# Edge encoding rebuilt as packed fp8 bit features, with the code table, feature load order, result permutation and fallback keys remapped to match

A Trainium2 kernel in Tile, reviewed for correctness before it was run.

## The reference

~~~python
import numpy as np
def setup_inputs():
    N, E, D = 512, 65536, 1024
    return {
        "features": np.random.randn(N, D).astype(np.float32),
        "src": np.random.randint(0, N, size=(E,)).astype(np.int64),
        "dst": np.random.randint(0, N, size=(E,)).astype(np.int64),
        "w": np.random.randn(D, D).astype(np.float32),
    }
def reference(features, src, dst, w):
    N, D = features.shape
    src_feat = features[src]
    msg = src_feat @ w
    out = np.zeros((N, D), dtype=np.float32)
    np.add.at(out, dst, msg)
    return out.astype(np.float32)
import numpy as _np_drawn
_drawn = setup_inputs
def setup_inputs():
    _np_drawn.random.seed(125018694)
    return _drawn()
~~~

## The kernel before

This version passed the check below.

~~~python
from contextlib import ExitStack
import concourse.bass as bass
import concourse.tile as tile
from concourse import bass_utils, mybir
from concourse._compat import with_exitstack
from concourse.masks import make_identity
F32 = mybir.dt.float32
F16 = mybir.dt.float16
BF16 = mybir.dt.bfloat16
F8 = mybir.dt.float8e5
F8E4 = mybir.dt.float8e4
I32 = mybir.dt.int32
I16 = mybir.dt.int16
Alu = mybir.AluOpType
Act = mybir.ActivationFunctionType
DR = mybir.MatmulPerfMode.DoubleRow
P = 128
N = 512
D = 1024
E = 65536
NT = E // P
NS = N // P
ND = D // P
LANES = 4
KR = 32
KU = 29
HALVES = 2
HR = P // HALVES
BK = 4
BT = HALVES * BK
NB = NT // BT
NG = NT // LANES
WD, WS = 64, 32
NW = WS + WD
FAR = -(2.0 ** 32)
CHUNKS = (32, 64, 96, 160, 160)
def count_in_full(ctx, tc, sb, ring, psum, raw, f_sb, w_sb, out):
    nc = tc.nc
    ident = sb.tile([P, P], F16, name="ident")
    make_identity(nc, ident[:])
    ft_sb = sb.tile([P, ND, NS, P], F16, name="ft_sb")
    h_sb = sb.tile([P, NS, D], F16, name="h_sb")
    for i in range(NS):
        ps = psum.tile([P, ND, P], F16, name="ft_ps", tag="bank")
        for m in range(ND):
            nc.tensor.transpose(ps[:, m, :], f_sb[:, i, m * P : (m + 1) * P], ident[:])
        nc.vector.tensor_copy(ft_sb[:, :, i, :], ps[:])
        for h in range(2):
            ps = psum.tile([P, 512], F32, name="h_ps", tag="bank")
            for m in range(ND):
                nc.tensor.matmul(
                    ps[:], ft_sb[:, m, i, :], w_sb[:, m, h * 512 : (h + 1) * 512], start=(m == 0), stop=(m == ND - 1)
                )
            nc.vector.tensor_copy(h_sb[:, i, h * 512 : (h + 1) * 512], ps[:])
    keys = sb.tile([P, 2, NT], I16, name="keys")
    low = sb.tile([P, NT], I16, name="low")
    nc.vector.tensor_copy(keys[:, 1, :], raw[:, 0, :, 0])
    nc.vector.tensor_copy(low[:], raw[:, 1, :, 0])
    nc.vector.tensor_scalar(keys[:, 0, :], low[:], 384, None, op0=Alu.bitwise_and)
    nc.vector.tensor_scalar(low[:], low[:], 127, None, op0=Alu.bitwise_and)
    half = sb.tile([P, 2, NT], I16, name="half")
    nc.vector.tensor_scalar(half[:, 0, :], low[:], 1, None, op0=Alu.logical_shift_right)
    nc.vector.tensor_scalar(half[:, 1, :], low[:], 1, 6, op0=Alu.bitwise_and, op1=Alu.logical_shift_left)
    for a in range(2):
        nc.vector.tensor_tensor(keys[:, 0, :], keys[:, 0, :], half[:, a, :], op=Alu.add)
    W = 4
    wide = sb.tile([P, N], I16, name="wide")
    nc.gpsimd.iota(wide[:], pattern=[[1, N]], base=0, channel_multiplier=0)
    zero = sb.tile([P, N], BF16, name="zero")
    nc.vector.memset(zero[:], 0.0)
    full = [psum.tile([P, N], F32, name=f"full{i}", tag="bank") for i in range(NS)]
    for i in range(NS):
        nc.tensor.matmul(full[i][:], zero[:, 0:P], zero[:], start=True, stop=False, skip_group_check=True)
    key = sb.tile([P, 2, W], I16, name="key")
    hot = sb.tile([P, 2, W, N], BF16, name="hot")
    with tc.For_i(0, NT, W) as t:
        nc.vector.tensor_copy(key[:, 0, :], keys[:, 0, bass.ds(t, W)])
        nc.vector.tensor_copy(key[:, 1, :], keys[:, 1, bass.ds(t, W)])
        for a in range(2):
            nc.vector.tensor_tensor(
                hot[:, a],
                wide[:].unsqueeze(1).broadcast_to([P, W, N]),
                key[:, a].unsqueeze(2).broadcast_to([P, W, N]),
                op=Alu.is_equal,
            )
        for u in range(W):
            for i in range(NS):
                nc.tensor.matmul(
                    full[i][:], hot[:, 0, u, i * P : (i + 1) * P], hot[:, 1, u, :],
                    start=False, stop=False, skip_group_check=True,
                )
    whole = sb.tile([P, N], I32, name="whole")
    part = sb.tile([P, N], I32, name="part")
    c16 = sb.tile([P, 2, NS, N], F16, name="c16")
    for i in range(NS):
        nc.tensor.matmul(full[i][:], zero[:, 0:P], zero[:], start=False, stop=True, skip_group_check=True)
        nc.vector.tensor_copy(whole[:], full[i][:])
        nc.vector.tensor_scalar(part[:], whole[:], 255, None, op0=Alu.bitwise_and)
        nc.vector.tensor_copy(c16[:, 0, i, :], part[:])
        nc.vector.tensor_scalar(part[:], whole[:], 8, None, op0=Alu.logical_shift_right)
        nc.vector.tensor_copy(c16[:, 1, i, :], part[:])
    for b in range(NS):
        o_sb = ring.tile([P, D], F32, name="o_full", tag="o_full", bufs=1)
        for h in range(2):
            ps = [psum.tile([P, 512], F32, name=f"part_ps{a}", tag="bank") for a in range(2)]
            for a in range(2):
                for i in range(NS):
                    nc.tensor.matmul(
                        ps[a][:], c16[:, a, i, b * P : (b + 1) * P], h_sb[:, i, h * 512 : (h + 1) * 512],
                        start=(i == 0), stop=(i == NS - 1),
                    )
            o = o_sb[:, h * 512 : (h + 1) * 512]
            nc.vector.tensor_copy(o, ps[0][:])
            nc.vector.scalar_tensor_tensor(o, ps[1][:], 256.0, o, op0=Alu.mult, op1=Alu.add)
        nc.sync.dma_start(out[b * P : (b + 1) * P, :], o_sb[:])
@with_exitstack
def kernel_body(
    ctx: ExitStack,
    tc: tile.TileContext,
    features: bass.AP,
    src: bass.AP,
    dst: bass.AP,
    w: bass.AP,
    out: bass.AP,
):
    nc = tc.nc
    sb = ctx.enter_context(tc.tile_pool(name="sb", bufs=1))
    ring = ctx.enter_context(tc.tile_pool(name="ring", bufs=4))
    acc = ctx.enter_context(tc.tile_pool(name="acc", bufs=1, space=bass.MemoryType.PSUM))
    psum = ctx.enter_context(tc.tile_pool(name="psum", bufs=6, space=bass.MemoryType.PSUM))
    def bank(name, dtype=F32, cols=512):
        return psum.tile([P, cols], dtype, name=name, tag="bank")
    order = ExitStack()
    order.enter_context(tc.manual_schedule())
    v = nc.vector
    raw = sb.tile([P, 2, NT, 4], I16, name="raw")
    src_v = src.rearrange("(p j) -> p j", p=P)
    dst_v = dst.rearrange("(p j) -> p j", p=P)
    for lo, hi in ((0, 32), (32, 128), (128, NT)):
        nc.sync.dma_start(raw[:, 0, lo:hi], dst_v[:, lo:hi].bitcast(I16))
        (nc.scalar if lo == 0 else nc.sync).dma_start(raw[:, 1, lo:hi], src_v[:, lo:hi].bitcast(I16))
    f_sb = sb.tile([P, NS, D], F16, name="f_sb")
    w_sb = sb.tile([P, ND, D], F16, name="w_sb")
    def load_f(a):
        nc.gpsimd.dma_start(
            f_sb[64 * a : 64 * a + 64], features.rearrange("(i q a) d -> a q i d", i=NS, a=2)[a]
        )
    def load_w(h):
        nc.gpsimd.dma_start(
            w_sb[:, 4 * h : 4 * h + 4, :],
            w[512 * h : 512 * h + 512, :].rearrange("(m p) d -> p m d", p=P),
        )
    row = sb.tile([P, 1], I16, name="row")
    nc.gpsimd.iota(row[:], pattern=[[0, 1]], base=0, channel_multiplier=1)
    codes = sb.tile([P, 3, KR], BF16, name="codes")
    nc.gpsimd.memset(codes[:], 0.0)
    for k in range(4):
        nc.gpsimd.memset(codes[:, 0:2, 24 + k : 25 + k], 116.0 * 256.0 ** k)
    nc.gpsimd.memset(codes[:, 2, 28:29], 1.0)
    even = sb.tile([P, 2], F32, name="even")
    nc.gpsimd.memset(even[:], 0.0)
    for l in range(LANES):
        nc.gpsimd.memset(even[KR * l : KR * l + KR, l % 2 : l % 2 + 1], 1.0)
    ones = sb.tile([P, 1], F32, name="ones")
    nc.gpsimd.memset(ones[:], 1.0)
    feats = [sb.tile([P, max(CHUNKS) // BK, KR, BK], BF16, name=f"feat{a}") for a in range(2)]
    blank = sb.tile([P, P], BF16, name="blank")
    v.memset(blank[:], 0.0)
    for a in range(2):
        nc.scalar.copy(
            feats[a][:, :, KU:KR, :].rearrange("p g r t -> p g (r t)"),
            blank[:, 0:1].unsqueeze(2).broadcast_to([P, max(CHUNKS) // BK, BK * (KR - KU)]),
        )
    junk = bank("junk")
    def warm(n):
        for _ in range(n):
            nc.tensor.matmul(
                junk[:], blank[:], blank[:].unsqueeze(1).broadcast_to([P, 4, P]), start=True, stop=True
            )
    wkey = sb.tile([P, 3, 3], I16, name="wkey")
    code_t = sb.tile([P, NW], BF16, name="code_t")
    code_2 = sb.tile([P, 2, NW], BF16, name="code_2")
    for j, m in ((0, 3), (1, 3), (2, 1)):
        v.tensor_scalar(
            wkey[:, :, j], row[:].broadcast_to([P, 3]), 2 * j, m, op0=Alu.logical_shift_right, op1=Alu.bitwise_and
        )
    v.tensor_scalar(wkey[:, 1, 2:3], wkey[:, 1, 2:3], 2.0, None, op0=Alu.add)
    for k in range(4):
        for o, g in ((codes[:, 0:2, k : k + 17 : 8], slice(0, 2)), (codes[:, 2, 4 + k : 21 + k : 8], 2)):
            v.tensor_scalar(o, wkey[:, g], float(k), FAR, op0=Alu.not_equal, op1=Alu.mult)
    v.transpose(code_t[:], codes[:].rearrange("p g r -> p (g r)"))
    for a in range(2):
        v.tensor_scalar(code_2[:, a, :], code_t[:], even[:, a : a + 1], None, op0=Alu.mult)
    warm(8)
    x16 = sb.tile([P, 2, NT], I16, name="x16")
    odd = sb.tile([P, NT], I16, name="odd")
    field = sb.tile([P, NT], I16, name="field")
    byte = sb.tile([P, NT], BF16, name="byte")
    todo = []
    ready = [0]
    credit = [0.0]
    def do():
        op, ns, z = todo.pop(0)
        op()
        credit[0] -= ns
        ready[0] = z or ready[0]
    def spend(ns):
        credit[0] += ns
        while todo and credit[0] >= todo[0][1]:
            do()
    def need(z):
        while ready[0] < z:
            do()
            credit[0] = max(credit[0], 0.0)
    def then(op, n, rate, z=None):
        todo.append((op, 70 + n * rate, z))
    def bits(o, x, sh, m, n):
        then(lambda: v.tensor_scalar(o, x, sh, m, op0=Alu.logical_shift_right, op1=Alu.bitwise_and), n, 0.26)
    def mac(o, a, s, b, n):
        then(lambda: v.scalar_tensor_tensor(o, a, s, b, op0=Alu.mult, op1=Alu.add), n, 1.04)
    dig = sb.tile([P, 4, 2, NT], I16, name="dig")
    rows = sb.tile([P, NG, P], BF16, name="rows")
    def prep(a, lo, n):
        c = slice(lo, lo + n)
        z = (lo + n) // BK
        feat = feats[a % 2][:, 0 : n // BK]
        def by4(x):
            return x.rearrange("p (g t) -> p g t", t=BK)
        def hot4(k, on_act=False):
            o = feat[:, :, k : k + 25 : 4, :].rearrange("p g j t -> p j g t")
            d = dig[:].rearrange("p j a c -> p (j a) c")[:, 0:7, c].rearrange("p j (g t) -> p j g t", t=BK)
            if on_act:
                then(lambda: nc.scalar.activation(o, d, Act.Relu, scale=-1.0, bias=1.0), 0, 0.0)
            else:
                then(lambda: v.tensor_scalar(o, d, float(k), None, op0=Alu.is_equal), 7 * n, 0.26)
        then(lambda: v.tensor_copy(x16[:, :, c], raw[:, :, c, 0]), 2 * n, 1.04)
        x, xd, xs = x16[:, :, c], x16[:, 0, c], x16[:, 1, c]
        bits(dig[:, 0, :, c], x, 3, 3, 2 * n)
        bits(dig[:, 1, :, c], x, 5, 3, 2 * n)
        bits(dig[:, 2, 0, c], xd, 7, 3, n)
        bits(dig[:, 2, 1, c], xs, 0, 1, n)
        bits(dig[:, 3, :, c], x, 1, 3, 2 * n)
        bits(field[:, c], xs, 7, 3, n)
        bits(odd[:, c], xd, 0, 1, n)
        hot4(0, on_act=a == 0)
        mac(field[:, c], odd[:, c], 4.0, field[:, c], n)
        hot4(1)
        then(lambda: v.tensor_scalar(byte[:, c], field[:, c], 12.0, 4.0, op0=Alu.mult, op1=Alu.add), n, 0.26)
        hot4(2)
        mac(feat.bitcast(I16)[:, :, 28, :], by4(dig[:, 3, 1, c]), 1024.0, by4(byte[:].bitcast(I16)[:, c]), n)
        hot4(3)
        def turn(g0, g1):
            then(lambda: v.transpose(
                rows[:, g0:g1, :].rearrange("p g e -> p (g e)").bitcast(I32),
                feat[:, g0 - lo // BK : g1 - lo // BK].rearrange("p g r t -> p (g r t)").bitcast(I32)
                .rearrange("p (g r t) -> p g t r", r=KR, t=2),
            ), 16 * 4 * (g1 - g0), 1.04, g1)
        step = 4 if a == 0 else 8
        for g0 in range(lo // BK, z, step):
            turn(g0, min(g0 + step, z))
    hot = [None] * NB
    def score(b):
        ps = [psum.tile([P, BK, NW], F32, name=f"score{a}", tag="bank", padded_shape=[P, BK, 128]) for a in range(HALVES)]
        for k in range(0, BK, 2):
            for a in range(HALVES):
                r = slice(HR * a, HR * a + HR)
                nc.tensor.matmul(
                    ps[a][:, k : k + 2, :], rows[r, (b * BK + k) // 2, :], code_2[r], start=True, stop=True
                )
        return ps
    def clip(b, ps):
        hot[b] = [ring.tile([P, BK, NW], I32, name=f"hot{a}", tag="hot", bufs=16) for a in range(HALVES)]
        for a in range(HALVES):
            if (b >= 10 and b % 2 == 1 and a == 1):
                v.tensor_scalar(hot[b][a][:], ps[a][:], 0.0, None, op0=Alu.max)
            else:
                nc.scalar.activation(hot[b][a][:], ps[a][:], Act.Relu)
        spend((700 if b < 12 else 400))
    cnt = [acc.tile([P, 256], F32, name=f"cnt{a}", tag=f"cnt{a}", padded_shape=[P, 512]) for a in range(HALVES)]
    def count(b):
        for t in range(HALVES):
            o8 = hot[b][t][:].rearrange("p k w -> p (k w)").bitcast(F8).rearrange("p (k c) -> p k c", k=BK)
            for k in range(0, BK, 2):
                for a in range(HALVES):
                    r = slice(HR * a, HR * a + HR)
                    nc.tensor.matmul(
                        cnt[a][:],
                        o8[r, k : k + 2, 4 * WD : 4 * NW],
                        o8[r, k : k + 2, 0 : 4 * WD],
                        start=(b == 0 and t == 0 and k == 0),
                        stop=(b == NB - 1 and t == HALVES - 1 and k == BK - 2),
                        perf_mode=DR,
                    )
    for a, n in enumerate(CHUNKS):
        prep(a, sum(CHUNKS[:a]), n)
    def before(b):
        return [c for c in range(NB) if min(c + (2 if c < 4 else 3), NB) == b]
    for b in range(NB + 1):
        for c in before(b):
            count(c)
        if b == NB:
            break
        need((b + 1) * BT // LANES)
        clip(b, score(b))
        warm((1 if b < 4 else 0))
        if b == 28:
            go = sb.tile([1, 1], I16, name="go")
            nc.gpsimd.tensor_copy(go[:], x16[0:1, 0, ready[0] * BK - 1 : ready[0] * BK])
            load_f(0)
            load_f(1)
            load_w(0)
            load_w(1)
    v_i = sb.tile([P, 256], I32, name="v_i")
    dig_i = sb.tile([P, 2, NS, 256], I32, name="dig_i")
    sums = sb.tile([P, 3], F32, name="sums")
    spare = sb.tile([P, NS * 256], BF16, name="spare")
    def digit(j, i, c=slice(0, 256)):
        k = 3 * i + 12 * j
        if k == 21:
            v.tensor_scalar(dig_i[:, j, i, c], v_i[:, c], k, None, op0=Alu.logical_shift_right)
        else:
            v.tensor_scalar(dig_i[:, j, i, c], v_i[:, c], k, 7, op0=Alu.logical_shift_right, op1=Alu.bitwise_and)
    part = [sb.tile([P, P], F32, name=f"part{h}") for h in range(2)]
    half = (slice(0, P), slice(P, 256))
    for h, c in enumerate(half):
        nc.scalar.copy(part[h][:], cnt[0][:, c])
    for h, c in enumerate(half):
        v.tensor_tensor(v_i[:, c], part[h][:], cnt[1][:, c], op=Alu.add)
        digit(0, 0, c)
    digit(0, 1)
    whole = sb.tile([P, 256], F32, name="whole_f")
    for h, c in enumerate(half):
        v.tensor_tensor(whole[:, c], part[h][:], cnt[1][:, c], op=Alu.add)
    for i in range(2, NS):
        digit(0, i)
    for i in range(NS):
        digit(1, i)
    v.tensor_reduce(sums[:, 2:3], whole[:], axis=mybir.AxisListType.X, op=Alu.max)
    v.tensor_scalar(sums[:, 2:3], sums[:, 2:3], 2.0**24, 2.0**20, op0=Alu.is_ge, op1=Alu.mult)
    at_ps = [bank(f"at{m}") for m in range(ND - 2)]
    at_ps += [acc.tile([P, 512], F32, name=f"at_last{a}", tag=f"cnt{a}") for a in range(2)]
    at_sb = sb.tile([P, ND, 2, 256], F16, name="at_sb")
    for j in range(2):
        c = slice(256 * j, 256 * j + 256)
        for i in range(NS):
            parts = [(m, 0, 256) for m in range(ND)]
            if i == j == 0:
                parts = [(m, lo, lo + P) for lo in (0, P) for m in range(ND - 2)] + parts[-2:]
            for m, lo, hi in parts:
                nc.tensor.matmul(
                    at_ps[m][:, 256 * j + lo : 256 * j + hi], f_sb[:, i, m * P : (m + 1) * P],
                    dig_i[:, j, i, lo:hi].bitcast(F8E4)[:, 0::4],
                    start=(i == j == lo == 0), stop=(i == NS - 1), skip_group_check=True,
                )
        for m in range(ND):
            if m % 2:
                v.tensor_scalar(at_sb[:, m, j, :], at_ps[m][:, c], 2.0**9, None, op0=Alu.mult)
            else:
                nc.scalar.activation(at_sb[:, m, j, :], at_ps[m][:, c], Act.Copy, scale=2.0**9)
        nc.scalar.activation(
            spare[:], dig_i[:, j].rearrange("p i c -> p (i c)"), Act.Copy, accum_out=sums[:, j : j + 1]
        )
    out_v = out.rearrange("(b p two) d -> two b p d", p=P, two=2)
    flag = sb.tile([1, 1], I32, name="flag")
    rs = sb.tile([P, 1], F32, name="rs")
    for n, (j, b) in enumerate(((0, 0), (0, 1), (1, 0), (1, 1))):
        for lo, hi in ((0, 512), (512, 1024)) if n < 3 else ((0, 512), (512, 768), (768, 896), (896, 1024)):
            ps = psum.tile([P, hi - lo], F32, name="o_ps", tag="bank", padded_shape=[P, 512])
            for m in range(ND):
                nc.tensor.matmul(
                    ps[:], at_sb[:, m, j, b * P : (b + 1) * P], w_sb[:, m, lo:hi], start=(m == 0), stop=(m == ND - 1)
                )
            o_sb = ring.tile([P, hi - lo], F32, name="o_sb", tag="o_sb", bufs=6, padded_shape=[P, 512])
            on_act = lo in (0, 768)
            (nc.scalar.copy if on_act else v.tensor_copy)(o_sb[:], ps[:])
            (nc.scalar if lo == 768 else nc.sync).dma_start(out_v[j, b, :, lo:hi], o_sb[:])
        if n == 0:
            v.tensor_reduce(rs[:], sums[:], axis=mybir.AxisListType.X, op=Alu.add)
        if n == 1:
            tot_ps = psum.tile([1, 1], F32, name="tot_ps", tag="bank", padded_shape=[P, 512])
            nc.tensor.matmul(tot_ps[:], rs[:], ones[:], start=True, stop=True)
            v.tensor_scalar(flag[:], tot_ps[:], float(E), None, op0=Alu.not_equal)
    order.close()
    over = nc.values_load(flag[0:1, 0:1], min_val=0, max_val=1)
    with tc.If(over > 0):
        count_in_full(ctx, tc, sb, ring, psum, raw, f_sb, w_sb, out)
_INS = ['features', 'src', 'dst', 'w']
_OUTS = [((512, 1024), 'float32')]
def kernel(**inputs):
    import numpy as _np
    import concourse.bacc as _bacc
    import concourse.tile as _tile
    from concourse import mybir as _mybir
    from concourse.bass_utils import run_bass_kernel_spmd as _run
    nc = _bacc.Bacc("TRN2", target_bir_lowering=False, num_devices=1)
    arrays, args = {}, []
    for name in _INS:
        a = _np.ascontiguousarray(inputs[name])
        if a.dtype.kind in "iu":
            a = a.astype(_np.int64)
        arrays[f"in_{name}_dram"] = a
        args.append(nc.dram_tensor(f"in_{name}_dram", a.shape, _mybir.dt.from_np(a.dtype), kind="ExternalInput").ap())
    for i, (shape, dtype) in enumerate(_OUTS):
        dt = _mybir.dt.from_np(_np.dtype(dtype))
        args.append(nc.dram_tensor(f"out_{i}_dram", shape, dt, kind="ExternalOutput").ap())
    with _tile.TileContext(nc) as tc:
        kernel_body(tc, *args)
    r = _run(nc, [arrays], core_ids=[0])
    got = tuple(r.results[0][f"out_{i}_dram"] for i in range(len(_OUTS)))
    return got[0]
~~~

## The change

The change replaces the bf16 one-hot digit features with bytes read as float8e5. Five key bits of each index become set/clear byte pairs, one more dst bit selects the column group, and two-bit fields are placed straight into fp8 exponents and mantissas. Four edges share one int32, so the DVE transposes and the `rows` buffer halve and most preparation is int16 bit logic. The new bit order moves source nodes to other partitions and destination nodes to other columns. `load_f`, the `at_sb` evacuation, `out_v` and the fallback keys are therefore rewritten to match.

~~~diff
--- before.py
+++ after.py
@@ -10,8 +10,9 @@
 F8 = mybir.dt.float8e5
 F8E4 = mybir.dt.float8e4
 I32 = mybir.dt.int32
 I16 = mybir.dt.int16
+U8 = mybir.dt.uint8
 Alu = mybir.AluOpType
 Act = mybir.ActivationFunctionType
 DR = mybir.MatmulPerfMode.DoubleRow
 P = 128
@@ -22,18 +23,18 @@
 NS = N // P
 ND = D // P
 LANES = 4
 KR = 32
-KU = 29
+KU = 25
 HALVES = 2
 HR = P // HALVES
 BK = 4
 BT = HALVES * BK
 NB = NT // BT
-NG = NT // LANES
 WD, WS = 64, 32
 NW = WS + WD
-FAR = -(2.0 ** 32)
+FAR = -(2.0 ** 39)
+BITS = (2, 3, 4, 7, 8, 0)
 CHUNKS = (32, 64, 96, 160, 160)
 def count_in_full(ctx, tc, sb, ring, psum, raw, f_sb, w_sb, out):
     nc = tc.nc
     ident = sb.tile([P, P], F16, name="ident")
@@ -53,17 +54,15 @@
                 )
             nc.vector.tensor_copy(h_sb[:, i, h * 512 : (h + 1) * 512], ps[:])
     keys = sb.tile([P, 2, NT], I16, name="keys")
     low = sb.tile([P, NT], I16, name="low")
+    bits = sb.tile([P, NT], I16, name="bits")
     nc.vector.tensor_copy(keys[:, 1, :], raw[:, 0, :, 0])
     nc.vector.tensor_copy(low[:], raw[:, 1, :, 0])
-    nc.vector.tensor_scalar(keys[:, 0, :], low[:], 384, None, op0=Alu.bitwise_and)
-    nc.vector.tensor_scalar(low[:], low[:], 127, None, op0=Alu.bitwise_and)
-    half = sb.tile([P, 2, NT], I16, name="half")
-    nc.vector.tensor_scalar(half[:, 0, :], low[:], 1, None, op0=Alu.logical_shift_right)
-    nc.vector.tensor_scalar(half[:, 1, :], low[:], 1, 6, op0=Alu.bitwise_and, op1=Alu.logical_shift_left)
-    for a in range(2):
-        nc.vector.tensor_tensor(keys[:, 0, :], keys[:, 0, :], half[:, a, :], op=Alu.add)
+    nc.vector.tensor_scalar(keys[:, 0, :], low[:], 3, 7, op0=Alu.bitwise_and, op1=Alu.logical_shift_left)
+    for m, right in ((384, 2), (28, 0), (96, 5)):
+        nc.vector.tensor_scalar(bits[:], low[:], m, right, op0=Alu.bitwise_and, op1=Alu.logical_shift_right)
+        nc.vector.tensor_tensor(keys[:, 0, :], keys[:, 0, :], bits[:], op=Alu.add)
     W = 4
     wide = sb.tile([P, N], I16, name="wide")
     nc.gpsimd.iota(wide[:], pattern=[[1, N]], base=0, channel_multiplier=0)
     zero = sb.tile([P, N], BF16, name="zero")
@@ -127,10 +126,8 @@
     sb = ctx.enter_context(tc.tile_pool(name="sb", bufs=1))
     ring = ctx.enter_context(tc.tile_pool(name="ring", bufs=4))
     acc = ctx.enter_context(tc.tile_pool(name="acc", bufs=1, space=bass.MemoryType.PSUM))
     psum = ctx.enter_context(tc.tile_pool(name="psum", bufs=6, space=bass.MemoryType.PSUM))
-    def bank(name, dtype=F32, cols=512):
-        return psum.tile([P, cols], dtype, name=name, tag="bank")
     order = ExitStack()
     order.enter_context(tc.manual_schedule())
     v = nc.vector
     raw = sb.tile([P, 2, NT, 4], I16, name="raw")
@@ -140,63 +137,64 @@
         nc.sync.dma_start(raw[:, 0, lo:hi], dst_v[:, lo:hi].bitcast(I16))
         (nc.scalar if lo == 0 else nc.sync).dma_start(raw[:, 1, lo:hi], src_v[:, lo:hi].bitcast(I16))
     f_sb = sb.tile([P, NS, D], F16, name="f_sb")
     w_sb = sb.tile([P, ND, D], F16, name="w_sb")
-    def load_f(a):
-        nc.gpsimd.dma_start(
-            f_sb[64 * a : 64 * a + 64], features.rearrange("(i q a) d -> a q i d", i=NS, a=2)[a]
-        )
+    def load_f():
+        for u in range(4):
+            nc.gpsimd.dma_start(
+                f_sb[32 * u : 32 * u + 32],
+                features[128 * u : 128 * u + 128].rearrange("(k y i) d -> y k i d", k=4, i=NS),
+            )
     def load_w(h):
         nc.gpsimd.dma_start(
             w_sb[:, 4 * h : 4 * h + 4, :],
             w[512 * h : 512 * h + 512, :].rearrange("(m p) d -> p m d", p=P),
         )
     row = sb.tile([P, 1], I16, name="row")
     nc.gpsimd.iota(row[:], pattern=[[0, 1]], base=0, channel_multiplier=1)
+    shift = sb.tile([P, 5], I16, name="shift")
+    nc.gpsimd.iota(shift[:], pattern=[[1, 5]], base=0, channel_multiplier=0)
     codes = sb.tile([P, 3, KR], BF16, name="codes")
     nc.gpsimd.memset(codes[:], 0.0)
-    for k in range(4):
-        nc.gpsimd.memset(codes[:, 0:2, 24 + k : 25 + k], 116.0 * 256.0 ** k)
-    nc.gpsimd.memset(codes[:, 2, 28:29], 1.0)
+    nc.gpsimd.memset(codes[:, 0, 10:11], FAR)
+    nc.gpsimd.memset(codes[:, 1, 11:12], FAR)
+    nc.gpsimd.memset(codes[:, 0:2, 22:23], 27.0 * 2.0**14)
+    nc.gpsimd.memset(codes[:, 2, 23:24], -12.0 * 2.0**14)
+    nc.gpsimd.memset(codes[:, 2, 24:25], 24.0 * 2.0**14)
     even = sb.tile([P, 2], F32, name="even")
     nc.gpsimd.memset(even[:], 0.0)
     for l in range(LANES):
         nc.gpsimd.memset(even[KR * l : KR * l + KR, l % 2 : l % 2 + 1], 1.0)
     ones = sb.tile([P, 1], F32, name="ones")
     nc.gpsimd.memset(ones[:], 1.0)
-    feats = [sb.tile([P, max(CHUNKS) // BK, KR, BK], BF16, name=f"feat{a}") for a in range(2)]
+    feats = [sb.tile([P, max(CHUNKS) // BK, KR], I32, name=f"feat{a}") for a in range(2)]
     blank = sb.tile([P, P], BF16, name="blank")
     v.memset(blank[:], 0.0)
     for a in range(2):
         nc.scalar.copy(
-            feats[a][:, :, KU:KR, :].rearrange("p g r t -> p g (r t)"),
-            blank[:, 0:1].unsqueeze(2).broadcast_to([P, max(CHUNKS) // BK, BK * (KR - KU)]),
+            feats[a][:, :, KU:KR], blank[:].bitcast(I32)[:, 0:1].unsqueeze(2).broadcast_to([P, max(CHUNKS) // BK, KR - KU])
         )
-    junk = bank("junk")
+    junk = psum.tile([P, 512], F32, name="junk", tag="bank")
     def warm(n):
         for _ in range(n):
             nc.tensor.matmul(
-                junk[:], blank[:], blank[:].unsqueeze(1).broadcast_to([P, 4, P]), start=True, stop=True
+                junk[:], blank[0:HR, :], blank[0:HR, :].unsqueeze(1).broadcast_to([HR, 4, P]), start=True, stop=True
             )
-    wkey = sb.tile([P, 3, 3], I16, name="wkey")
+    wbit = sb.tile([P, 5], I16, name="wbit")
     code_t = sb.tile([P, NW], BF16, name="code_t")
     code_2 = sb.tile([P, 2, NW], BF16, name="code_2")
-    for j, m in ((0, 3), (1, 3), (2, 1)):
-        v.tensor_scalar(
-            wkey[:, :, j], row[:].broadcast_to([P, 3]), 2 * j, m, op0=Alu.logical_shift_right, op1=Alu.bitwise_and
-        )
-    v.tensor_scalar(wkey[:, 1, 2:3], wkey[:, 1, 2:3], 2.0, None, op0=Alu.add)
-    for k in range(4):
-        for o, g in ((codes[:, 0:2, k : k + 17 : 8], slice(0, 2)), (codes[:, 2, 4 + k : 21 + k : 8], 2)):
-            v.tensor_scalar(o, wkey[:, g], float(k), FAR, op0=Alu.not_equal, op1=Alu.mult)
+    v.tensor_tensor(wbit[:], row[:].broadcast_to([P, 5]), shift[:], op=Alu.logical_shift_right)
+    v.tensor_scalar(wbit[:], wbit[:], 1, None, op0=Alu.bitwise_and)
+    for c in range(2):
+        for o, x in (
+            (codes[:, 0:2, c : c + 9 : 2], wbit[:].unsqueeze(1).broadcast_to([P, 2, 5])),
+            (codes[:, 2, 12 + c : 12 + c + 9 : 2], wbit[:]),
+        ):
+            v.tensor_scalar(o, x, float(c), FAR, op0=Alu.is_equal, op1=Alu.mult)
     v.transpose(code_t[:], codes[:].rearrange("p g r -> p (g r)"))
     for a in range(2):
         v.tensor_scalar(code_2[:, a, :], code_t[:], even[:, a : a + 1], None, op0=Alu.mult)
     warm(8)
-    x16 = sb.tile([P, 2, NT], I16, name="x16")
-    odd = sb.tile([P, NT], I16, name="odd")
-    field = sb.tile([P, NT], I16, name="field")
-    byte = sb.tile([P, NT], BF16, name="byte")
     todo = []
     ready = [0]
     credit = [0.0]
     def do():
@@ -213,85 +211,89 @@
             do()
             credit[0] = max(credit[0], 0.0)
     def then(op, n, rate, z=None):
         todo.append((op, 70 + n * rate, z))
-    def bits(o, x, sh, m, n):
-        then(lambda: v.tensor_scalar(o, x, sh, m, op0=Alu.logical_shift_right, op1=Alu.bitwise_and), n, 0.26)
-    def mac(o, a, s, b, n):
-        then(lambda: v.scalar_tensor_tensor(o, a, s, b, op0=Alu.mult, op1=Alu.add), n, 1.04)
-    dig = sb.tile([P, 4, 2, NT], I16, name="dig")
-    rows = sb.tile([P, NG, P], BF16, name="rows")
+    raw8 = raw[:].rearrange("p a t x -> p a (t x)").bitcast(U8).rearrange("p a (t x) -> p a t x", x=8)
+    pack = [sb.tile([P, 2, 2, max(CHUNKS) // BK, 2], I32, name=f"pack{a}") for a in range(2)]
+    side = [sb.tile([P, max(CHUNKS) // BK, 2], I16, name=f"side{a}") for a in range(2)]
+    rows = sb.tile([P, NT // BK, KR], I32, name="rows")
+    rows8 = rows[:].rearrange("p g e -> p (g e)").bitcast(F8).rearrange("p (g e) -> p g e", e=P)
     def prep(a, lo, n):
-        c = slice(lo, lo + n)
-        z = (lo + n) // BK
-        feat = feats[a % 2][:, 0 : n // BK]
-        def by4(x):
-            return x.rearrange("p (g t) -> p g t", t=BK)
-        def hot4(k, on_act=False):
-            o = feat[:, :, k : k + 25 : 4, :].rearrange("p g j t -> p j g t")
-            d = dig[:].rearrange("p j a c -> p (j a) c")[:, 0:7, c].rearrange("p j (g t) -> p j g t", t=BK)
-            if on_act:
-                then(lambda: nc.scalar.activation(o, d, Act.Relu, scale=-1.0, bias=1.0), 0, 0.0)
-            else:
-                then(lambda: v.tensor_scalar(o, d, float(k), None, op0=Alu.is_equal), 7 * n, 0.26)
-        then(lambda: v.tensor_copy(x16[:, :, c], raw[:, :, c, 0]), 2 * n, 1.04)
-        x, xd, xs = x16[:, :, c], x16[:, 0, c], x16[:, 1, c]
-        bits(dig[:, 0, :, c], x, 3, 3, 2 * n)
-        bits(dig[:, 1, :, c], x, 5, 3, 2 * n)
-        bits(dig[:, 2, 0, c], xd, 7, 3, n)
-        bits(dig[:, 2, 1, c], xs, 0, 1, n)
-        bits(dig[:, 3, :, c], x, 1, 3, 2 * n)
-        bits(field[:, c], xs, 7, 3, n)
-        bits(odd[:, c], xd, 0, 1, n)
-        hot4(0, on_act=a == 0)
-        mac(field[:, c], odd[:, c], 4.0, field[:, c], n)
-        hot4(1)
-        then(lambda: v.tensor_scalar(byte[:, c], field[:, c], 12.0, 4.0, op0=Alu.mult, op1=Alu.add), n, 0.26)
-        hot4(2)
-        mac(feat.bitcast(I16)[:, :, 28, :], by4(dig[:, 3, 1, c]), 1024.0, by4(byte[:].bitcast(I16)[:, c]), n)
-        hot4(3)
-        def turn(g0, g1):
-            then(lambda: v.transpose(
-                rows[:, g0:g1, :].rearrange("p g e -> p (g e)").bitcast(I32),
-                feat[:, g0 - lo // BK : g1 - lo // BK].rearrange("p g r t -> p (g r t)").bitcast(I32)
-                .rearrange("p (g r t) -> p g t r", r=KR, t=2),
-            ), 16 * 4 * (g1 - g0), 1.04, g1)
+        G = n // BK
+        g0 = lo // BK
+        feat = feats[a % 2][:, 0:G]
+        f16 = feats[a % 2][:].rearrange("p g r -> p (g r)").bitcast(I16).rearrange("p (g r) -> p g r", r=2 * KR)[:, 0:G]
+        x = pack[a % 2]
+        x16 = x[:].rearrange("p h a g c -> p (h a g c)").bitcast(I16).rearrange(
+            "p (h a g c) -> p h a g c", h=2, a=2, c=4)[:, :, :, 0:G]
+        x8 = x[:].rearrange("p h a g c -> p (h a g c)").bitcast(U8).rearrange(
+            "p (h a g c) -> p h a g c", h=2, a=2, c=8)[:, :, :, 0:G]
+        w16 = side[a % 2][:, 0:G]
+        def narrow(h):
+            then(lambda: v.tensor_copy(
+                x8[:, h, :, :, 0:4], raw8[:, :, lo : lo + n, h].rearrange("p a (g t) -> p a g t", t=BK)
+            ), 2 * n, 0.52)
+        def bit(q):
+            left = 5 - BITS[q] % 8
+            op = Alu.logical_shift_left if left >= 0 else Alu.logical_shift_right
+            i = x16[:, BITS[q] // 8, 0:2 if q < 5 else 1]
+            o = f16[:, :, 4 * q : 4 * q + 48].rearrange("p g (a z) -> p a g z", a=2)[:, :, :, 0:4] if q < 5 else f16[:, :, 20:24].unsqueeze(1)
+            then(lambda: v.tensor_scalar(o, i, abs(left), 0x2020, op0=op, op1=Alu.bitwise_and), 2 * n if q < 5 else n, 0.26)
+        def value(o, i, m, k):
+            then(lambda: v.tensor_scalar(o, i, m, k, op0=Alu.bitwise_and, op1=Alu.bitwise_xor), n // 2, 0.26)
+        dst, sr = x16[:, 0, 0, :, 0:2], x16[:, 0, 1, :, 0:2]
+        narrow(0)
+        narrow(1)
+        value(f16[:, :, 44:46], dst, 0x6060, 0x0C0C)
+        value(w16, dst, 0x0202, 0x0C0C)
+        for h in range(2):
+            then(lambda h=h: v.tensor_scalar(x16[:, h, :, :, 2:4], x16[:, h, :, :, 0:2], -1, None, op0=Alu.bitwise_xor), n, 0.26)
+        value(f16[:, :, 46:48], sr, 0x6363, 0x0F0F)
+        bit(0)
+        bit(1)
+        then(lambda: v.scalar_tensor_tensor(f16[:, :, 48:50], sr, 0x6060, w16, op0=Alu.bitwise_and, op1=Alu.bitwise_or), n // 2, 1.04)
+        for q in range(2, 6):
+            bit(q)
         step = 4 if a == 0 else 8
-        for g0 in range(lo // BK, z, step):
-            turn(g0, min(g0 + step, z))
+        for h in range(0, G, step):
+            e = min(h + step, G)
+            then(lambda h=h, e=e: v.transpose(
+                rows[:, g0 + h : g0 + e].rearrange("p g r -> p (g r)"), feat[:, h:e].rearrange("p g r -> p (g r)")
+            ), 32 * (e - h), 1.04, g0 + e)
     hot = [None] * NB
     def score(b):
-        ps = [psum.tile([P, BK, NW], F32, name=f"score{a}", tag="bank", padded_shape=[P, BK, 128]) for a in range(HALVES)]
+        ps = [psum.tile([P, BK, NW], F32, name="score", tag="bank", padded_shape=[P, BK, 128]) for _ in range(HALVES)]
         for k in range(0, BK, 2):
             for a in range(HALVES):
                 r = slice(HR * a, HR * a + HR)
                 nc.tensor.matmul(
-                    ps[a][:, k : k + 2, :], rows[r, (b * BK + k) // 2, :], code_2[r], start=True, stop=True
+                    ps[a][:, k : k + 2, :], rows8[r, (b * BK + k) // 2, :], code_2[r], start=True, stop=True
                 )
         return ps
     def clip(b, ps):
-        hot[b] = [ring.tile([P, BK, NW], I32, name=f"hot{a}", tag="hot", bufs=16) for a in range(HALVES)]
+        hot[b] = []
         for a in range(HALVES):
-            if (b >= 10 and b % 2 == 1 and a == 1):
-                v.tensor_scalar(hot[b][a][:], ps[a][:], 0.0, None, op0=Alu.max)
+            h = ring.tile([P, BK, NW], I32, name="hot", tag="hot", bufs=16)
+            if (b % 5 in (0, 2) and a == 1):
+                v.tensor_scalar(h[:], ps[a][:], 0.0, None, op0=Alu.max)
             else:
-                nc.scalar.activation(hot[b][a][:], ps[a][:], Act.Relu)
-        spend((700 if b < 12 else 400))
+                nc.scalar.activation(h[:], ps[a][:], Act.Relu)
+            hot[b].append(h)
+        spend(400)
     cnt = [acc.tile([P, 256], F32, name=f"cnt{a}", tag=f"cnt{a}", padded_shape=[P, 512]) for a in range(HALVES)]
+    begun = [False]
+    def pair(o8, last):
+        for a in range(HALVES):
+            r = slice(HR * a, HR * a + HR)
+            nc.tensor.matmul(
+                cnt[a][:], o8[r, :, 4 * WD : 4 * NW], o8[r, :, 0 : 4 * WD], start=not begun[0], stop=last, perf_mode=DR
+            )
+        begun[0] = True
     def count(b):
         for t in range(HALVES):
             o8 = hot[b][t][:].rearrange("p k w -> p (k w)").bitcast(F8).rearrange("p (k c) -> p k c", k=BK)
             for k in range(0, BK, 2):
-                for a in range(HALVES):
-                    r = slice(HR * a, HR * a + HR)
-                    nc.tensor.matmul(
-                        cnt[a][:],
-                        o8[r, k : k + 2, 4 * WD : 4 * NW],
-                        o8[r, k : k + 2, 0 : 4 * WD],
-                        start=(b == 0 and t == 0 and k == 0),
-                        stop=(b == NB - 1 and t == HALVES - 1 and k == BK - 2),
-                        perf_mode=DR,
-                    )
+                pair(o8[:, k : k + 2], b == NB - 1 and t == HALVES - 1 and k == BK - 2)
     for a, n in enumerate(CHUNKS):
         prep(a, sum(CHUNKS[:a]), n)
     def before(b):
         return [c for c in range(NB) if min(c + (2 if c < 4 else 3), NB) == b]
@@ -303,12 +305,11 @@
         need((b + 1) * BT // LANES)
         clip(b, score(b))
         warm((1 if b < 4 else 0))
         if b == 28:
-            go = sb.tile([1, 1], I16, name="go")
-            nc.gpsimd.tensor_copy(go[:], x16[0:1, 0, ready[0] * BK - 1 : ready[0] * BK])
-            load_f(0)
-            load_f(1)
+            go = sb.tile([1, 1], I32, name="go")
+            nc.gpsimd.tensor_copy(go[:], rows[0:1, ready[0] - 1, 0:1])
+            load_f()
             load_w(0)
             load_w(1)
     v_i = sb.tile([P, 256], I32, name="v_i")
     dig_i = sb.tile([P, 2, NS, 256], I32, name="dig_i")
@@ -336,9 +337,9 @@
     for i in range(NS):
         digit(1, i)
     v.tensor_reduce(sums[:, 2:3], whole[:], axis=mybir.AxisListType.X, op=Alu.max)
     v.tensor_scalar(sums[:, 2:3], sums[:, 2:3], 2.0**24, 2.0**20, op0=Alu.is_ge, op1=Alu.mult)
-    at_ps = [bank(f"at{m}") for m in range(ND - 2)]
+    at_ps = [psum.tile([P, 512], F32, name=f"at{m}", tag="bank") for m in range(ND - 2)]
     at_ps += [acc.tile([P, 512], F32, name=f"at_last{a}", tag=f"cnt{a}") for a in range(2)]
     at_sb = sb.tile([P, ND, 2, 256], F16, name="at_sb")
     for j in range(2):
         c = slice(256 * j, 256 * j + 256)
@@ -353,15 +354,15 @@
                     start=(i == j == lo == 0), stop=(i == NS - 1), skip_group_check=True,
                 )
         for m in range(ND):
             if m % 2:
-                v.tensor_scalar(at_sb[:, m, j, :], at_ps[m][:, c], 2.0**9, None, op0=Alu.mult)
+                v.tensor_scalar(at_sb[:, m, j, :].rearrange("p (u k y) -> p u k y", y=8, k=4), at_ps[m][:, c].rearrange("p (u y k) -> p u k y", y=8, k=4), 2.0**9, None, op0=Alu.mult)
             else:
-                nc.scalar.activation(at_sb[:, m, j, :], at_ps[m][:, c], Act.Copy, scale=2.0**9)
+                nc.scalar.activation(at_sb[:, m, j, :].rearrange("p (u k y) -> p u k y", y=8, k=4), at_ps[m][:, c].rearrange("p (u y k) -> p u k y", y=8, k=4), Act.Copy, scale=2.0**9)
         nc.scalar.activation(
             spare[:], dig_i[:, j].rearrange("p i c -> p (i c)"), Act.Copy, accum_out=sums[:, j : j + 1]
         )
-    out_v = out.rearrange("(b p two) d -> two b p d", p=P, two=2)
+    out_v = out.rearrange("(p j b) d -> j b p d", j=2, b=2)
     flag = sb.tile([1, 1], I32, name="flag")
     rs = sb.tile([P, 1], F32, name="rs")
     for n, (j, b) in enumerate(((0, 0), (0, 1), (1, 0), (1, 1))):
         for lo, hi in ((0, 512), (512, 1024)) if n < 3 else ((0, 512), (512, 768), (768, 896), (896, 1024)):
~~~

## The check

The check is the build for the chip, then a run in the instruction-level simulator with its race detector on. The run must end, and the outputs must be finite and agree with the reference within bounds. The ways it can end:

A. it passes
B. a data race: two accesses to the same memory (SBUF, PSUM or DRAM) that nothing orders, a PSUM bank conflict among them
C. a semaphore race: a wait that different increments can meet, or an increment or clear that is not ordered with a wait and can change what the wait sees
D. deadlock or hang: instructions wait on each other for ever, whether the build finds the cycle, the simulator stops, or the run times out
E. NaN or inf turns up in an output or on the way
F. wrong values: finite, but they differ from the reference by more than the check allows
G. a read of memory that was never written or still holds another tile's data, or an access out of bounds
H. the build refuses the kernel: no space, an operand or instruction that the hardware rules do not allow, or a check of the builder such as low-precision accumulation
I. the chip stops the program with an error

## The review, before the run

**Bit features.** `bit(q)` shifts by `5 - BITS[q] % 8` and masks with 0x2020. For bits 2, 3, 4, 7, 8, 0 the shifts are left 3, 2, 1, right 2, left 5, left 5. Each lands the bit at position 5 of its own byte, and bits crossing from the neighbouring byte are masked off. The right shift takes bit 15 to bit 13, so sign extension does not matter. 0x20 in e5m2 is 2^-7, and FAR·2^-7 = -2^32. The largest positive partial, 144·2^24, is smaller, so any mismatch stays negative and the clip gives zero.

**Value features.**
- Feature 22 has exponent 16·b6 + 8·b5 + 3. With code 27·2^14 it gives 108·256^k, at most 108·2^24, which fits int32.
- Features 23 and 24 give 4·256^k·(-12(1+(3-s)/4) + 24(1+d1/2)) = 12·(1+s+4·d1)·256^k.
- Read as e5m2 bytes, 108 is 2^12 and 12(1+f) is 2^(3f-12). The product is 8^f with f = s + 4·d1, matching `k = 3 * i + 12 * j`.
- The largest exponent field in a feature or hot byte is 27, so no byte is inf or NaN. All code values are exact in bf16.

**Initialisation.** Features 0–9 and 12–21 come from q<5, 10–11 from q=5, 22–24 from the two `value` calls and the `scalar_tensor_tensor`. Features 25–31 come from the one-time zero copy over all 40 groups. The slice `4q:4q+48` ends at 64 for q=4, exactly the row. Every chunk rewrites all 25 live features before its transposes.

**Code table.** `c : c + 9 : 2` selects five columns for both c. Feature 2q (bit set) is penalised where wbit is 0, and 2q+1 where it is 1. Columns 10 and 11 select the group by dst bit 0.

**Layout.** A cnt row is 32u+4y+k for src = 128u+32k+4y+i. `"(k y i) d -> y k i d"` flattens to 4y+k per block, which agrees. A cnt column is 128g+32u+4y+k. The evacuation makes it 128g+32u+8k+y, so dst = 4p+2j+b, which is exactly `"(p j b) d"`. The fallback key, (src&3)·128 + 32u + 4y + k, also agrees.

**Ordering.**
- Chunks end at groups 8, 24, 48, 88, 128. `need` asks for 2(b+1), reaching 128 at b=63, so `todo` never runs dry early.
- `pack`, `side` and `feats` alternate by chunk. Vector writes and reads them in program order, and Tile tracks the dependencies.
- `go` reads `rows[0:1, ready[0] - 1, 0:1]`, which an emitted transpose has written.

**PSUM and rings.** Two `cnt` banks plus six `bank` slots make eight. The two row halves write different banks. `begun` stays false for both halves of the first pair, so each cnt bank gets exactly one start; stop falls on b=63, t=1, k=2. Sixteen hot slots hold eight batches, while counting lags by at most three. Every wait looks back in one emission order, so no cycle appears.

**Build rules.** Mixed operand widths already existed (F16 with F8E4), so F8 with BF16 is not a new kind of operand pair. Engine patterns use at most three free dimensions. SBUF use falls.

**Least trusted: `load_f`.** The destination is [32, 4, 1024] and the source [8, 4, 4, 1024]. The raw loads already pair [P, n, 4] with [P, 4n], so unequal shapes are accepted. The source merges to three dimensions because i and d are contiguous. The Trainium skill's DMA page warns about SBUF patterns that step partitions in a later dimension. The pattern written here steps partitions only in dim 0, so the risk exists only if the builder splits the 32.

**Second doubt.** `scalar_tensor_tensor` with 0x6060 and bitwise ops needs an integer immediate. `tensor_scalar` already takes such immediates here, but this builder was previously given floats only. The XOR with -1 is a smaller version of the same doubt.

**Numerics.** The final matmuls and scales are unchanged. With 65536 random edges over 262144 cells, a count of 8 is very unlikely, so the fallback should not run.

Chances: A 77%, B 2%, C 1%, D 2%, E 1%, F 7%, G 2%, H 7%, I 1%.

Forecast: A

## The result

The version passed the check. It also gave the right result on a Trainium2 chip.

## An earlier try

An earlier version of this change was refused by the build:

~~~text
ValueError: Shape length mismatch: shape has 3 dimensions, padded_shape has 2 dimensions
  line 405, in kernel: kernel_body(tc, *args)
  line 306, in kernel_body: clip(b, score(b))
  line 264, in score: ps = [psum.tile([P, BK, NW], F32, name="score", tag="bank", padded_shape=[P, 512]) for _ in range(HALVES)]
~~~

From that version to this one:

~~~diff
--- before.py
+++ after.py
@@ -261,7 +261,7 @@
             ), 32 * (e - h), 1.04, g0 + e)
     hot = [None] * NB
     def score(b):
-        ps = [psum.tile([P, BK, NW], F32, name="score", tag="bank", padded_shape=[P, 512]) for _ in range(HALVES)]
+        ps = [psum.tile([P, BK, NW], F32, name="score", tag="bank", padded_shape=[P, BK, 128]) for _ in range(HALVES)]
         for k in range(0, BK, 2):
             for a in range(HALVES):
                 r = slice(HR * a, HR * a + HR)
@@ -382,6 +382,9 @@
             nc.tensor.matmul(tot_ps[:], rs[:], ones[:], start=True, stop=True)
             v.tensor_scalar(flag[:], tot_ps[:], float(E), None, op0=Alu.not_equal)
     order.close()
+    over = nc.values_load(flag[0:1, 0:1], min_val=0, max_val=1)
+    with tc.If(over > 0):
+        count_in_full(ctx, tc, sb, ring, psum, raw, f_sb, w_sb, out)
 _INS = ['features', 'src', 'dst', 'w']
 _OUTS = [((512, 1024), 'float32')]
 def kernel(**inputs):
~~~

## Which parts matter

Each of these was run through the same check:

- the change without its part at lines 268 to 293 (from `ps[a][:, k : k + 2, :], rows[r, (b * BK + k) // 2, :], code_2[r], star`) of the kernel before: was refused by the build ("AssertionError: Invalid lhsT dtype int32 /   line 407, in kernel: kernel_body(tc, *args) /   line 305, in kernel_body: clip(b, score(b))")

## Why

The change holds because one bit order is carried through every place that depends on it.

**Scores.** `bit(q)` leaves 0x20 in the byte of each edge whose bit is set, which float8e5 reads as 2^-7. With `FAR = -(2.0 ** 39)` a mismatch costs 2^32, above the largest positive partial of 144·2^24, so the clip returns zero. Keeping the old FAR of -2^32 would cost only 2^25 per mismatch, and wrong columns would survive the clip (not run).

**Values.**
- Feature 22 gives 108·256^k, whose byte reads as 2^12.
- Features 23 and 24 sum to (-84 + 12s + 96 + 48·d1)·256^k = 12(1+s+4·d1)·256^k, whose byte reads as 2^(3f-12) with f = s + 4·d1.
- The product is 8^f, which `k = 3 * i + 12 * j` expects.
- No exponent field exceeds 27, so no byte is inf or NaN.

**Layout.**
- A count row is 32u+4y+k for src = 128u+32k+4y+i. `"(k y i) d -> y k i d"` loads features in that order.
- A count column is 128g+32u+4y+k. The `"p (u y k) -> p u k y"` evacuation turns it into 128g+32u+8k+y, so dst = 4p+2j+b, as `"(p j b) d -> j b p d"` says.
- Changing `load_f` without `out_v`, or dropping the evacuation's reordering, would give finite values in wrong rows (not run).

**Initialisation.** Each chunk rewrites features 0 to 24. `feats[a][:, :, KU:KR]` zeroes 25 to 31 with `KU = 25`. At 29, features 25 to 28 would be transposed unwritten (not run). `go` reads `rows[0:1, ready[0] - 1, 0:1]`, a group whose transpose has already been emitted.

**Deferred work.** The lambdas in `prep` run later. Those created in its loops bind `h` and `e` as defaults, and the others take their values from one call's own locals. Without the default, the two complement operations would use whatever `h` held when they ran (not run).

**Ordering.** `pack`, `side` and `feats` alternate between two buffers, and Vector writes and reads them in program order, apart from the one-time zero fill by Scalar. Tile tracks tile accesses and places the semaphores. In emission order, at most three batches of `hot` are uncounted once `clip(b)` is emitted, six of sixteen slots. In `pair`, `begun[0]` becomes true only after both halves, so each `cnt` bank starts once. Setting it inside the loop over `a` would have left `cnt[1]` without a start (not run).

**What the other runs decide.** The part-removed run put back the old operand in `score`, together with the old `clip` and `count`, and was refused at `clip(b, score(b))` with "Invalid lhsT dtype int32". An int32 `rows` therefore cannot be passed as it stands; that the view must be float8 follows from the byte encoding, not from that run. That run shows a need of the builder and tests no numbers.

The earlier try was refused because `padded_shape=[P, 512]` has two dimensions and the tile has three. The tile call is the first statement in `score`, so it fails on the first call. By then `need` had already emitted the first chunk's preparation up to its first transpose. The mixed-width views and integer immediates had thus passed the builder calls, and the rank mismatch was the fault that the build reported. That version also lacked the closing `with tc.If(over > 0):` block, which this one restores.

**Not settled.** Nothing shows the fallback branch being taken. Its new keys, (src&3)·128 + 32u + 4y + k, agree with `f_sb` on paper, but no run shown tests their values. No run isolates `load_f`, the evacuation or `out_v`.

## On a chip

A simulator pass leaves open whether the four feature loads address SBUF on hardware as written; the Trainium skill's page "DMA: Bandwidth & Descriptors" warns that a later dimension stepping partitions builds, runs and lands elsewhere. As written, `f_sb[32 * u : 32 * u + 32]` steps partitions in dim 0 only, and the reported chip run gave the right result for its inputs. That chip result says nothing of the fallback if its branch was not taken.

## The review in hindsight

The forecast was right. The deciding step was the layout algebra, from "A cnt row is 32u+4y+k" to "dst = 4p+2j+b, which is exactly `"(p j b) d"`", together with the exponent arithmetic for features 22 to 24. These closed the likeliest wrong-value paths by number.

Both named doubts came out clean. `load_f` was accepted, and the integer immediate in `scalar_tensor_tensor` was accepted.

Its build check did not compare the rank of `padded_shape` with the tile's shape, and had no need to: the line shown keeps `padded_shape=[P, BK, 128]` beside `[P, BK, NW]` from the kernel that passed, and changes the tile name and the loop variable. The earlier try was refused at that allocation. The fallback keys were checked only by algebra, and no run shown goes further.

## What to carry to other kernels

When a change reorders the bits of an index, write the row and column formula once and check it against every consumer: the load, the evacuation, the output view and any fallback path. When a tile's dtype changes, check every matmul that takes it: here an int32 `rows` passed to `score` without its float8 view was refused by the build. When an allocation is rewritten, compare the rank of `padded_shape` with the rank of the shape; a mismatch there stopped an earlier try. A guarded branch that the test data may not enter needs its own proof or run.
